# A change to a kernel

A Trainium2 kernel in Tile. Each change is traced through the code before it is run; then its result is given, and at the end why.

## The inputs

From the reference program:

~~~python
D_MODEL = 1024
BATCH = 1
SEQ = 256
DEPTH = 1
MEM_LEN = 256
POOL_WINDOWS = (2, 4, 8, 16)
POOL_GROUPS = 4
POOL_GROUP_DIM = D_MODEL // 8
POOL_DIM = POOL_GROUPS * POOL_GROUP_DIM
MLA_HEADS = 8
QK_NOPE_DIM = 128
QK_ROPE_DIM = 64
V_HEAD_DIM = 128
Q_LORA_RANK = 384
KV_LORA_RANK = 256
MLA_V_DIM = MLA_HEADS * V_HEAD_DIM
ROPE_THETA = 10000.0
Q_BLOCK = 128
XATTN_HEADS = 4
XATTN_HEAD_DIM = 128
XATTN_DIM = XATTN_HEADS * XATTN_HEAD_DIM
N_BRANCHES = 3
IN_SPLIT_SIZES = (POOL_DIM, Q_LORA_RANK, KV_LORA_RANK, QK_ROPE_DIM, XATTN_DIM, N_BRANCHES * D_MODEL)
D_IN = sum(IN_SPLIT_SIZES)
N_GROUPS = 4
EXPERTS_PER_GROUP = 8
N_EXPERTS = N_GROUPS * EXPERTS_PER_GROUP
TOP_K = 2
D_EXPERT = D_MODEL // 4
MOE_BLOCK = 128
RMS_EPS = 1e-6
NEG_INF = -1e30
N_HEADS = 16
HEAD_DIM = D_MODEL // N_HEADS
N_MIXERS = 2
CHUNK = 64
LEFT_CHUNKS = 8
BAND = (LEFT_CHUNKS + 1) * CHUNK
REL_CLIP = 128
N_REL = (CHUNK - 1) + REL_CLIP + 1
N_A_LAYERS = (DEPTH + N_MIXERS - 1) // N_MIXERS
def setup_inputs(seed=0):
    out = dict(first_inputs(seed))
    for name, value in second_inputs(seed + 1).items():
        if name != "x":
            out[name + "_2"] = value
    return out
def setup_inputs(seed=0):
    import zlib
    import numpy as np
    out = dict(_drawn_inputs(seed))
    spreads = {}
    factors = {'gate_b': 3.337,
     'mem_norm_g': 2.777,
     'b_router_group': 8.0,
     'b_router_expert': 2.71,
     'g_post_mix_2': 3.501,
     'g_pre_ffn_2': 3.595,
     'g_post_ffn_2': 4.84}
    for name, (base, spread) in spreads.items():
        noise = np.random.default_rng([zlib.crc32(name.encode()), seed]).standard_normal(out[name].shape)
        drawn = base * np.exp(spread * noise) if base else spread * noise
        out[name] = __import__('jax').numpy.asarray(drawn.astype(out[name].dtype))
    for name, factor in factors.items():
        out[name] = (out[name] * factor).astype(out[name].dtype)
    return out
~~~

## The kernel

This version passes the check below. Parts that the changes do not touch are left out, as marked.

~~~python
import math
from collections import deque
from contextlib import ExitStack
import numpy as np
import concourse.bass as bass
import concourse.tile as tile
from concourse import mybir
from concourse.bass import ds
from concourse._compat import with_exitstack
F32 = mybir.dt.float32
F32R = mybir.dt.float32r
BF = mybir.dt.bfloat16
I32 = mybir.dt.int32
AF = mybir.ActivationFunctionType
OP = mybir.AluOpType
AX = mybir.AxisListType.X
EPS = 1e-6
NEG = -1.0e30
CAP = 32
C_ID, C_IOTA, C_IOT0, C_INVF, C_MASK, C_LST, C_END = 0, 128, 160, 192, 224, 352, 480
GAINS = [("mix_norm_g", 1024), ("q_norm_g", 384), ("kv_norm_g", 256), ("mem_norm_g", 1024),
         ("ffn_norm_g", 1024), ("final_norm_g", 1024), ("g_pre_mix_2", 1024), ("g_post_mix_2", 1024),
         ("g_pre_ffn_2", 1024), ("g_post_ffn_2", 1024), ("b_router_group", 4), ("b_router_expert", 32)]
G_OFF = {}
# ... lines 25 to 28 left out
G_LEN = _o
def _chunk_list():
    r = np.arange
    c = [("kv", "w_in", 0, 8, r(896, 1152)), ("q0", "w_in", 0, 8, r(512, 768)),
# ... lines 33 to 35 left out
         ("uqn0", "w_uq", 0, 3, np.concatenate([h * 192 + r(128) for h in range(0, 4)])),
         ("uqn1", "w_uq", 0, 3, np.concatenate([h * 192 + r(128) for h in range(4, 8)])),
         ("mk0", "w_mem_kv", 0, 8, r(0, 256)), ("mk1", "w_mem_kv", 0, 8, r(256, 512)),
         ("xq0", "w_in", 0, 8, r(1216, 1472)), ("xq1", "w_in", 0, 8, r(1472, 1728)),
         ("u0", "w_in", 0, 8, r(0, 256)), ("u1", "w_in", 0, 8, r(256, 512)),
         ("mv0", "w_mem_kv", 0, 8, r(512, 768)), ("mv1", "w_mem_kv", 0, 8, r(768, 1024))]
    def gate(i, j):
        return [(f"ga{i}_{j}", "w_in", 0, 8, 1728 + i * 1024 + j * 256 + r(256))]
    c += gate(0, 0)
    for i, (n, src, kt) in enumerate((("brp", "w_br_pool", 4), ("brm", "w_br_mla", 8), ("brx", "w_br_mem", 4))):
        for j in range(4):
            if i < 2 or j < 3:
                c += gate(i + (j == 3), (j + 1) % 4)
            c += [(f"{n}{j}", src, 0, kt, j * 256 + r(256))]
# ... lines 50 to 53 left out
    def qkv(n, g):
        return [(f"b{n}{g}", "w_qkv_2", 0, 8, "qkv".index(n) * 1024 + g * 256 + r(256))]
    for g in range(4):
        c += qkv("k", g) + qkv("q", g) + qkv("v", g)
    for g in range(4):
        c += [(f"bo{g}", "w_o_2", g * 256, 2, r(1024))]
    for i in range(12):
        if i < 11:
# ... lines 62 to 76 left out
C_LEN = _o
# ... lines 78 to 82 left out
    c[:, C_LST:C_LST + 128] = i[:, None] < i[None, :]
    c[:, C_IOTA:C_IOTA + 32] = np.arange(1, 33)
    c[:, C_IOT0:C_IOT0 + 32] = np.arange(32)
    c[:, C_INVF:C_INVF + 32] = (1.0 / (10000.0 ** (np.arange(0, 64, 2) / 64.0))).astype(np.float32)
    s = np.arange(256)
    pool = np.zeros((128, 4, 384), np.float32)
    for g, w in enumerate((2, 4, 8, 16)):
        d = s[None, :] - s[:, None]
        a = np.where((d >= 0) & (d < w), 1.0 / np.minimum(s + 1, w)[None, :], 0.0) - (d == 0)
        pool[:, g, :256] = a[:128]
        pool[:, g, 256:] = a[128:, 128:]
    return c, pool.reshape(128, 1536)
def layout(I):
    f = lambda n: np.ascontiguousarray(np.asarray(I[n]))
    W = {n: f(n)[0] for n in ("w_in", "w_uq", "w_uk", "w_uv", "w_mem_kv", "w_br_pool", "w_br_mla", "w_br_mem", "w_out",
                              "w_qkv_2", "w_o_2", "w_gate_2", "w_up_2", "w_down_2")}
    wd = np.empty(C_LEN, np.float32)
    for name, src, k0, kt, cols in CHUNKS:
        o, n, i, m = C_OFF[name]
        a = W[src][k0:k0 + kt * 128][:, cols].reshape(kt, 128, len(cols)).transpose(1, 0, 2)
        wd[o:o + 128 * n * m].reshape(128, m, n)[:, i] = a.reshape(128, n)
    turned = lambda n: np.ascontiguousarray(f(n)[0].reshape(256, 8, 128).transpose(2, 1, 0).reshape(128, 2048))
    c, pool = _constants()
    gb = f("gate_b")[0].reshape(3, 8, 128).transpose(2, 0, 1).reshape(128, 24)
    psc = f("pool_scale")[0].reshape(4, 128).T
    gmx, gme = (f(n)[0].reshape(8, 128).T for n in ("mix_norm_g", "mem_norm_g"))
    q, k = np.arange(128)[:, None], np.arange(128)[None, :]
    rb = f("rel_bias_2")[0]
    diag = rb[:, np.clip(q - k, -63, 128) + 63]
    diag = np.where((q < 64) & (k >= 64), np.float32(NEG), diag)
    off = rb[:, np.clip(q + 128 - k, -63, 128) + 63]
    bias = np.stack([off, diag], axis=2)
    return {
        "x": f("x")[0], "xT": turned("x"), "memT": turned("mem"),
        "pos": np.ascontiguousarray(f("positions")[0].reshape(2, 128).T),
        "wd": wd, "cst": c, "cpool": pool,
        "vecs": np.ascontiguousarray(np.concatenate([gb, psc, gmx, gme], axis=1)),
        "gains": np.concatenate([f(n).reshape(-1) for n, _ in GAINS]),
        "poolw": np.ascontiguousarray(f("pool_w")[0].transpose(1, 0, 2).reshape(128, 512)),
        "wr": np.ascontiguousarray(np.concatenate([f("w_router_group")[0], f("w_router_expert")[0]], axis=1).reshape(128, 288)),
        "bias": np.ascontiguousarray(bias.transpose(1, 0, 2, 3).reshape(128, 4096)),
        "weg": f("w_gate_e")[0], "weu": f("w_up_e")[0], "wed": f("w_down_e")[0],
    }
def body(ctx, tc, I, out, dbg=None, until=None, cfg=None):
    nc = tc.nc
    cfg = dict(dict(ia=0, ip=3, iw=(1, 3), io=2, s8=23, s4=2, s2=3, x1=2, s1=5, sm=16, la=2, la1=4, la2=2, la4=3, e2=2, e4=2, e5=4, laq=1, lq=(0, 1), lak=2, lav=2, warm=14, la3=(4, 5), dm=(17, 16, 12), d0=6, d1=3, d2=13, d3=14, at3=(1,0), db=14, d4=5, wide=2,
                    slow={"fg0", "fu0", "uqn1"}, native=set() | {f"eu{2 * i + 1}" for i in range(16)}), **(cfg or {}))
    dbg = dbg or {}
    SB = ctx.enter_context(tc.tile_pool(name="sb", bufs=1))
    PS = ctx.enter_context(tc.tile_pool(name="ps", bufs=8, space=bass.MemoryType.PSUM))
    ctx.enter_context(tc.manual_schedule())
    cnt = [0]
    def nm(s):
        cnt[0] += 1
        return f"{s}_{cnt[0]}"
    def slots(tag):
        def new(shape, dt=F32, name=tag):
            return SB.tile(shape, dt, tag=tag, bufs=cfg[tag], name=nm(name))
        return new
    s8, s4, s2, s1, sm = (slots(t) for t in ("s8", "s4", "s2", "s1", "sm"))
    def keep(shape, dt=F32, name="k"):
        n = nm(name)
        return SB.tile(shape, dt, tag=n, bufs=1, name=n)
    def bank(shape, dt=F32, name="ps"):
        return PS.tile(shape, dt, tag="ps", bufs=8, name=nm(name))
    def dump(name, t):
        if name in dbg:
            nc.gpsimd.dma_start(dbg[name], t)
    act, dve, pe, pool = nc.scalar, nc.vector, nc.tensor, nc.gpsimd
    def copy(eng, o, i):
        if eng is act:
            act.activation(o, i, AF.Copy)
        else:
            dve.tensor_copy(o, i)
    def split(hi, lo, src):
        act.activation(hi, src, AF.Copy)
        dve.tensor_sub(lo, src, hi.bitcast(F32))
    LAST = {f"ed{e}": None for e in range(28, 32)}
    bias = {}
    def load_bias(g, eng):
        bias[g] = s4([128, 4, 256], name="bias")
        eng.dma_start(bias[g].rearrange("p h k -> p (h k)"), I["bias"][:, 1024 * g:1024 * g + 1024])
    BY_K = {"kv", "q0", "q1", "mv0", "mv1", "u0", "u1", "bv0", "bv1", "bv2", "bv3", "fg0", "fu0"}
    class Stream:
        def __init__(self, items):
            self.items, self.raw, self.parts = items, {}, {}
            self.units, self.first = [], []
            for c, (n, ap, shape) in enumerate(items):
                self.first.append(len(self.units))
                whole = n[0] == "e" or n in cfg["native"] or int(np.prod(shape[1:])) <= 1024
                self.units += [(c, h, 1 if whole else 2) for h in range(1 if whole else 2)]
            self.nl = self.nu = self.i = 0
            self.depth, self.la, self.later = cfg["d0"], cfg["la"], None
        def load(self, pieces=1):
            n, ap, shape = self.items[self.nl]
# ... lines 178 to 197 left out
        def conv(self):
# ... lines 199 to 204 left out
            if nh == 2:
                if n in BY_K:
                    src = src[:, h * kt // 2:(h + 1) * kt // 2]
                else:
                    src = src[:, :, h * (w // kt) // 2:(h + 1) * (w // kt) // 2]
            if n[0] == "e" or n in cfg["native"]:
                self.parts[self.nu] = (src,)
            else:
# ... lines 213 to 215 left out
                act.activation(hi, src, AF.Copy)
                slow = n in cfg["slow"]
                if slow:
                    second = lambda: pool.tensor_tensor(out=lo, in0=src, in1=hi.bitcast(F32), op=OP.subtract)
                else:
                    second = lambda: dve.tensor_sub(lo, src, hi.bitcast(F32))
                if self.later is None or slow:
                    second()
                else:
                    self.later.append(second)
                self.parts[self.nu] = hi, lo
            if h == nh - 1:
                self.raw.pop(c)
            self.nu += 1
            while self.nl < min(c + 1 + self.depth, len(self.items)):
                self.load()
        def upto(self, n):
            while self.nu < min(n, len(self.units)):
                self.conv()
        def early(self, n):
            self.later = later = []
            self.upto(self.first[self.i + n])
            self.later = None
            return lambda: [f() for f in later]
        def halves(self, name):
            assert self.items[self.i][0] == name, (self.items[self.i][0], name)
            u = self.first[self.i]
            for h in range(self.units[u][2]):
                self.upto(u + h + 1 + self.la)
                yield self.parts.pop(u + h)
            self.i += 1
        def next(self, name):
            assert self.items[self.i][0] == name, (self.items[self.i][0], name)
            u = self.first[self.i]
            n = self.units[u][2]
            self.upto(u + n + self.la)
            self.i += 1
            return [self.parts.pop(u + h) for h in range(n)]
    def dense(cs):
        r = []
        for n, _, _, kt, cols in cs:
            o, w, i, m = C_OFF[n]
            r.append((n, I["wd"][o:o + 128 * w * m].rearrange("(p n) -> p n", p=128), (128, kt, len(cols))))
        return r
    def expert(n, e):
        j = 2 if n == "wed" else 8
        return [(f"e{n[2]}{e}", I[n][e].rearrange("(p j) f -> p (j f)", j=j), (128, j, 2048 // j))]
# ... lines 263 to 268 left out
    W = Stream(items)
    def wide_row(name, t, eng):
        o, w = G_OFF[name]
        eng.dma_start(t, bass.AP(tensor=I["gains"].tensor, offset=I["gains"].offset + o, ap=[[0, 128], [1, w]]))
    def gain(name, eng=pool, t=None):
        t = s4([128, G_OFF[name][1]], name="g") if t is None else t
        wide_row(name, t, eng)
        return t
    def rsqrt(m, r=None):
        n = m.shape[-1]
        t, y = sm([128, n]), sm([128, n])
        r = sm([128, n]) if r is None else r
        dve.tensor_scalar(r.bitcast(I32), m.bitcast(I32), -0.5, 0x5F3759DF, op0=OP.mult, op1=OP.add)
        dve.tensor_mul(t, r, r)
        dve.tensor_mul(y, t, m)
        dve.scalar_tensor_tensor(y, y, -10.0 / 3, y, op0=OP.add, op1=OP.mult)
        dve.scalar_tensor_tensor(r, y, 5.0, r, op0=OP.add, op1=OP.mult)
        dve.tensor_mul(t, r, r)
        dve.scalar_tensor_tensor(t, t, -27.0 / 1024, m, op0=OP.mult, op1=OP.mult)
        dve.scalar_tensor_tensor(r, t, 0.5625, r, op0=OP.add, op1=OP.mult)
        return r
    def rstd(ss, d):
        m = sm([128, ss.shape[-1]])
        dve.tensor_scalar(m, ss, 1.0 / d, EPS, op0=OP.mult, op1=OP.add)
        return rsqrt(m)
    def square_sum(src, acc):
        w = src.shape[-1]
        j = s2([128, 1024], BF, name="junk")
        act.activation(j[:, :w], src, AF.Square, accum_out=acc)
    def transposed(src, tt, b, hi, lo, whole=None):
        take_turned(turn(src, b), tt, b, hi, lo, whole)
    def turn(src, b):
        p = bank([128, 4, 128])
        for k in range(4):
            pe.transpose(p[:, k], src[:, (4 * b + k) * 128:(4 * b + k + 1) * 128], ident)
        return p
    def take_turned(p, tt, b, hi, lo, whole=None):
        o = [t[:, 4 * b:4 * b + 4, tt * 128:tt * 128 + 128] for t in (hi, lo, whole) if t is not None]
        if whole is not None:
            copy(act, o[2], p)
            p = o[2]
        split(o[0], o[1], p)
    def pieces(w, n0, n, kt):
        if w[0][0].shape[1] == kt:
            width = w[0][0].shape[2]
            c = slice(n0 % width, n0 % width + n)
            return [tuple(t[:, :, c] for t in w[n0 // width]) + (0,)]
        return [tuple(t[:, :, n0:n0 + n] for t in p) + (i * p[0].shape[1],) for i, p in enumerate(w)]
    def mm_tok(o, x, w, tt, n0=0, first=True, last=True, part="hl"):
        kt = x[0].shape[1]
        xs = slice(tt * 128, tt * 128 + 128)
        ps = pieces(w, n0, o.shape[-1], kt)
        if "h" in part:
            for hi, lo, k0 in ps:
                for k in range(hi.shape[1]):
                    pe.matmul(o, x[0][:, k0 + k, xs], hi[:, k], start=first and k0 + k == 0, stop=False)
                    pe.matmul(o, x[1][:, k0 + k, xs], hi[:, k], start=False, stop=False)
        if "l" in part:
            for hi, lo, k0 in ps:
                for k in range(hi.shape[1]):
                    pe.matmul(o, x[0][:, k0 + k, xs], lo[:, k], start=False, stop=last and k0 + k == kt - 1)
    def mm_col(o, x, w, b):
        kt = x[0].shape[1]
        (hi, lo, _), = pieces(w, b * 128, 128, kt)
        for k in range(kt):
            pe.matmul(o, hi[:, k], x[0][:, k], start=k == 0, stop=False)
            pe.matmul(o, hi[:, k], x[1][:, k], start=False, stop=False)
        for k in range(kt):
            pe.matmul(o, lo[:, k], x[0][:, k], start=False, stop=k == kt - 1)
    def col_chunk(name, x):
        p = bank([128, 2, 256])
        b = 0
        for w in W.halves(name):
            for i in range(w[0].shape[2] // 128):
                mm_col(p[:, b], x, [w], i)
                b += 1
        return p
    def tok_chunk(name, x):
        w = W.next(name)
        p = bank([128, 2, w[0][0].shape[2]])
        for tt in range(2):
            mm_tok(p[:, tt], x, w, tt)
        return p
    def accumulators():
        return [[bank([128, 512], name="acc") for _ in range(2)] for _ in range(2)]
    def k_part(w, acc, x, tt, first, last):
        for n in range(2):
            mm_tok(acc[tt][n], x, w, tt, n * 512, first, last)
    def k_chunk(name, acc, x, first, last):
        for n, w in enumerate(W.halves(name)):
            for tt in range(2):
                mm_tok(acc[tt][n], x, [w], tt, 0, first, last)
    cst, tri = keep([128, C_MASK], name="cst"), s1([128, 2, 128], name="tri")
    vecs = keep([128, 44], name="vecs")
    pos = keep([128, 2], I32, name="pos")
    X, mr = s8([128, 2, 1024], name="x"), s8([128, 8, 256], name="mr")
    g_qkv = s4([128, 640], name="g_qkv")
    g_q, g_kv = g_qkv[:, 0:384], g_qkv[:, 384:640]
    xr = s8([128, 8, 256], name="xr")
# ... lines 368 to 372 left out
    for tt in range(2):
# ... lines 374 to 383 left out
    nc.sync.dma_start(mr.rearrange("p k t -> p (k t)"), I["memT"])
    for _ in range(cfg["d0"] - 6):
        W.load()
    ident = cst[:, C_ID:C_ID + 128]
    mask = tri[:, 0]
    iota1 = cst[:, C_IOTA:C_IOTA + 32]
    def row_factors(r, eng=act):
        p = bank([128, 256])
        for tt in range(2):
            pe.matmul(p[:, tt * 128:tt * 128 + 128], r[:, tt:tt + 1].to_broadcast([128, 128]), ident, start=True, stop=True)
        t = s1([128, 256], name="rows")
        copy(eng, t, p)
        return t
    ss, mx = sm([128, 2]), keep([128, 2], name="mx")
    eps1 = keep([128, 1], name="eps")
    pool.memset(eps1, EPS)
    act.activation(ss[:, 0:1], eps1, AF.Copy)
    t, p = s1([128, 512], BF, name="warm"), bank([128, 512], name="warm")
    dve.memset(t, 1.0)
    for _ in range(cfg["warm"]):
        pe.matmul(p, t[:, 0:128], t, start=True, stop=True)
    p_kv = [bank([128, 256]) for _ in range(2)]
    hT = s8([128, 8, 256], F32R, name="hT"), s8([128, 8, 256], F32R, name="hT")
    W.la = 0
    def x_parts(k0):
        for k in range(k0, k0 + 4):
            g = vecs[:, 28 + k:29 + k]
            act.activation(hT[0][:, k], xr[:, k], AF.Copy, scale=g)
            dve.scalar_tensor_tensor(hT[1][:, k], xr[:, k], g, hT[0][:, k].bitcast(F32), op0=OP.mult, op1=OP.subtract)
    x_parts(0)
    w = W.next("kv")
    x_parts(4)
    for i, (hi, lo) in enumerate(w):
        for b in (hi, lo):
            for k in range(4 * i, 4 * i + 4):
                for a in range(2 if b is hi else 1):
                    for tt in range(2):
                        pe.matmul(p_kv[tt], hT[a][:, k, tt * 128:tt * 128 + 128], b[:, k % 4],
                                  start=(k, a) == (0, 0) and b is hi, stop=k == 7 and b is lo)
    cs = s2([128, 2, 2, 64], name="cs")
    cc, sn = cs[:, 0], cs[:, 1]
    posf = sm([128, 2])
    pool.tensor_copy(posf, pos)
    ang, kq, kh, kl, rr, wrap, part_c = [t[:, i] for t in (s1([128, 4, 2, 32], name="rope") for _ in range(2)) for i in range(4)][:7]
    MAGIC, PI = 12582912.0, 3.1415925
    for tt in range(2):
# ... lines 430 to 449 left out
    pool.tensor_scalar(r2, r2, PI, -PI, op0=OP.min, op1=OP.max)
    ssl, ssq = sm([128, 2]), sm([128, 2, 2])
    w = W.next("q0")
    for tt in range(2):
        square_sum(X[:, tt], ss[:, tt:tt + 1])
    for tt in range(2):
        square_sum(p_kv[tt], ssl[:, tt:tt + 1])
    dve.tensor_scalar(mx, ss, 1.0 / 1024, EPS, op0=OP.mult, op1=OP.add)
    W.la = cfg["la"]
    def latent_rstd(ss, d):
        dve.tensor_scalar(ss, ss, 1.0 / d, None, op0=OP.mult)
        dve.scalar_tensor_tensor(ss, mx, EPS, ss, op0=OP.mult, op1=OP.add)
        return rsqrt(ss)
    rl = latent_rstd(ssl, 256)
    ckv, cq = s2([128, 2, 256], name="ckv"), s4([128, 2, 384], name="cq")
    for tt in range(2):
# ... lines 466 to 468 left out
        for tt in range(2):
# ... lines 470 to 473 left out
    def latent(src, k0, kn, dst):
        p = bank([128, 2, 256])
        for k in range(kn):
            for tt in range(2):
                pe.transpose(p[:, k, tt * 128:tt * 128 + 128], src[:, tt, (k0 + k) * 128:(k0 + k + 1) * 128], ident)
        split(dst[0][:, k0:k0 + kn], dst[1][:, k0:k0 + kn], p[:, :kn])
    W.la = cfg["laq"]
# ... lines 481 to 483 left out
        for tt in range(2):
# ... lines 485 to 489 left out
    for tt in range(2):
# ... lines 491 to 494 left out
    for tt in range(2):
# ... lines 496 to 506 left out
    V = s8([128, 2, 1024], name="v")
    W.la = cfg["lav"]
    w = W.next("uv")
    W.la = cfg["la1"]
    for tt in range(2):
# ... lines 512 to 522 left out
    KVM = s8([128, 2, 1024], name="kvm")
    kmT = KVM[:, 0].rearrange("p (a b) -> p a b", a=4)
    VM = KVM[:, 1].rearrange("p (a b) -> p a b", a=2)
    def memk(i, p):
        dve.tensor_mul(kmT[:, 2 * i:2 * i + 2], p, rm_rows[:, None, :].to_broadcast([128, 2, 256]))
    def memv(i):
        p = tok_chunk(f"mv{i}", memT)
        for tt in range(2):
            act.activation(VM[:, tt, 256 * i:256 * i + 256], p[:, tt], AF.Copy, scale=rm[:, tt:tt + 1])
    def rope(o, src, tt, nh):
        t = s2([128, 8, 64], name="rt")[:, :nh]
        dve.tensor_mul(o, src, cc[:, tt, None, :].to_broadcast([128, nh, 64]))
        dve.tensor_mul(t[:, :, 0:32], src[:, :, 32:64], sn[:, tt, None, 0:32].to_broadcast([128, nh, 32]))
        dve.tensor_mul(t[:, :, 32:64], src[:, :, 0:32], sn[:, tt, None, 32:64].to_broadcast([128, nh, 32]))
        dve.tensor_add(o, o, t)
# ... lines 538 to 553 left out
    for tt in range(2):
# ... lines 555 to 557 left out
    QR = s8([128, 2, 1024], name="qr")
# ... lines 559 to 561 left out
    for tt in range(2):
# ... lines 563 to 571 left out
    W.depth = cfg["d1"]
    qnT = s8([128, 8, 256], name="qnT")
    def uqn(g):
        w = W.next(f"uqn{g}")
        for b in range(2):
            p = bank([128, 2, 256])
            for i in range(2):
                mm_col(p[:, i], cqT, w, 2 * b + i)
            copy(act, qnT[:, 4 * g + 2 * b:4 * g + 2 * b + 2], p)
# ... lines 581 to 584 left out
    for tt in range(2):
# ... lines 586 to 601 left out
    def soft_max(s, nh, scale, src=None):
        src = s if src is None else src
        mx, nx, su, rc = sm([128, 4]), sm([128, 4]), sm([128, 4]), sm([128, 4])
        dve.tensor_reduce(mx[:, :nh], src, axis=AX, op=OP.max)
        dve.tensor_scalar(nx[:, :nh], mx[:, :nh], -scale, None, op0=OP.mult)
        for h in range(nh):
            act.activation(s[:, h], src[:, h], AF.Exp, bias=nx[:, h:h + 1], scale=scale, accum_out=su[:, h:h + 1])
        return s, nh, su, rc
    def soft_div(s, nh, su, rc):
        dve.reciprocal(rc[:, :nh], su[:, :nh])
        for h in range(nh):
            dve.tensor_scalar(s[:, h], s[:, h], rc[:, h:h + 1], None, op0=OP.mult)
    class Heads:
        def __init__(self, g, pairs, score, mask_fn, scale, value, take):
            self.g, self.pairs, self.score, self.mask_fn = g, pairs, score, mask_fn
            self.scale, self.value, self.take = scale, value, take
            self.at = {h: (i, j) for i, hs in enumerate(pairs) for j, h in enumerate(hs)}
        def scores(self):
            self.p1 = [bank([128, 2, 256]) for _ in self.pairs]
            self.p0 = [bank([128, 2, 128]) for _ in self.pairs]
            for p, qt, n in ((self.p1, 1, 256), (self.p0, 0, 128)):
                for j in range(2):
                    for i, hs in enumerate(self.pairs):
                        self.score(p[i][:, j], 4 * self.g + hs[j], qt, n)
            t = s8([128, 3, 512], name="s")
            self.s1 = [t[:, i].rearrange("p (a b) -> p a b", a=2) for i in range(2)]
            self.s0 = t[:, 2].rearrange("p (a b) -> p a b", a=4)
        def soft(self):
            self.st = []
            for i in range(2):
                self.mask_fn(self.s1[i], self.p1[i], [4 * self.g + h for h in self.pairs[i]], 1)
                self.st.append(soft_max(self.s1[i], 2, self.scale))
            for k, hs in enumerate(self.pairs):
                self.mask_fn(self.s0[:, 2 * k:2 * k + 2], self.p0[k], [4 * self.g + h for h in hs], 0)
            self.st.append(soft_max(self.s0, 4, self.scale))
        def div(self):
            for st in self.st:
                soft_div(*st)
        def turn(self):
            self.pt = s8([128, 4, 384], name="pT")
            for h in range(4):
                b, j = self.at[h]
                pt = bank([128, 384])
                pe.transpose(pt[:, 128:256], self.s1[b][:, j, 0:128], ident)
                pe.transpose(pt[:, 256:384], self.s1[b][:, j, 128:256], ident)
                pe.transpose(pt[:, 0:128], self.s0[:, 2 * b + j], ident)
                copy(act if h % 2 else dve, self.pt[:, h], pt)
        def outputs(self):
            for i in range(2):
                po = bank([128, 2, 256])
                for h in (2 * i, 2 * i + 1):
                    self.value(po, 4 * self.g + h, self.pt[:, h])
                self.take(2 * self.g + i, po)
    def score_mla(o, h, qt, n):
        qs = slice(qt * 128, qt * 128 + 128)
        pe.matmul(o, qnT[:, h, qs], knT[:, h, 0:n], start=True, stop=False)
        pe.matmul(o, qrT[:, h // 2, qs], krT[:, h % 2, 0:n], start=False, stop=True)
    def mask_mla(s, p, hs, qt):
        if qt:
            copy(act, s[:, :, 0:128], p[:, :, 0:128])
        k = slice(128 * qt, 128 * qt + 128)
        dve.tensor_add(s[:, :, k], p[:, :, k], mask[:, None, :].to_broadcast([128, 2, 128]))
    def value_mla(po, h, pt):
        o = po[:, h % 2]
        vs = slice(h * 128, h * 128 + 128)
        pe.matmul(o, V[:, 0, vs], pt[:, 0:256], start=True, stop=False)
        pe.matmul(o[:, 128:256], V[:, 1, vs], pt[:, 256:384], start=False, stop=True)
    def take_mla(i, po):
        split(yT["mla"][0][:, 2 * i:2 * i + 2], yT["mla"][1][:, 2 * i:2 * i + 2], po)
    yT = {"mla": tuple(s8([128, 8, 256], F32R, name="mla") for _ in range(2))}
    XU = s8([128, 2, 1024], name="xu")
    xqT = XU[:, 0].rearrange("p (a b) -> p a b", a=4)
    u = XU[:, 1].rearrange("p (a b) -> p a b", a=2)
    def xq(i):
        dve.tensor_mul(xqT[:, 2 * i:2 * i + 2], col_chunk(f"xq{i}", hT), rx_rows[:, None, :].to_broadcast([128, 2, 256]))
    def up(i):
        p = tok_chunk(f"u{i}", hT)
        for tt in range(2):
            act.activation(u[:, tt, 256 * i:256 * i + 256], p[:, tt], AF.Copy, scale=rx[:, tt:tt + 1])
    gate = {}
    def gates(i, j):
        p = col_chunk(f"ga{i}_{j}", hT)
        gate[i, j] = t = s2([128, 2, 256], name="gate")
        dve.tensor_mul(t, p, rx_rows[:, None, :].to_broadcast([128, 2, 256]))
        for b in range(2):
            c = i * 8 + 2 * j + b
            act.activation(t[:, b], t[:, b], AF.Tanh, bias=hb[:, c:c + 1], scale=0.5)
# ... lines 689 to 704 left out
    A = [Heads(g, ((0, 1), (2, 3)), score_mla, mask_mla, 192 ** -0.5, value_mla, take_mla) for g in range(2)]
# ... lines 706 to 766 left out
    W.depth, W.la = cfg["d2"], cfg["la2"]
# ... lines 768 to 786 left out
    BIG = 3.0e38
    L = keep([128, 2, 40], name="L")
# ... lines 789 to 812 left out
    H = s8([128, 2, 1024], name="h2")
    ssx = sm([128, 2, 2])
    XG = [s4([128, 8, 128], name="xg") for _ in range(2)]
# ... lines 816 to 818 left out
    def seed(tt, n):
        acc2.append(bank([128, 512], name="acc"))
        pe.matmul(acc2[-1], ident, X1[:, tt, n * 512:n * 512 + 512], start=True, stop=False)
    def x1(tt, n):
        s = slice(n * 512, n * 512 + 512)
        dve.tensor_add(X1[:, tt, s], X1[:, tt, s], acc[tt][n])
        square_sum(X1[:, tt, s], ssx[:, tt, n:n + 1])
    def turn_x1(tt, b):
        p = bank([128, 4, 128])
        for k in range(4):
            pe.transpose(p[:, k], xj[tt][:, 4 * b + k], ident)
        return p
# ... lines 831 to 847 left out
    p_l = [bank([128, 36], name="logits") for _ in range(2)]
    dump("x1", X1)
    if until == "x1":
        return
    for tt in range(2):
# ... lines 853 to 857 left out
    for tt in range(2):
        act.activation(H[:, tt], X1[:, tt], AF.Copy, scale=r[:, tt:tt + 1])
    for tt in range(2):
        dve.scalar_tensor_tensor(L[:, tt, 0:4], p_l[tt][:, 0:4], r[:, tt:tt + 1], rb[:, 0:4], op0=OP.mult, op1=OP.add)
        dve.scalar_tensor_tensor(L[:, tt, 8:40], p_l[tt][:, 4:36], r[:, tt:tt + 1], rb[:, 4:36], op0=OP.mult, op1=OP.add)
    t = s1([128, 4, 64], name="router")
    em, er, ex = (t[:, i].rearrange("p (a b) -> p a b", a=2) for i in range(3))
    mg, me, eg, pen = (t[:, 3, 16 * i:16 * i + 16].rearrange("p (a b) -> p a b", a=2) for i in range(4))
    pen = pen[:, :, 0:4]
    for tt in range(2):
        dve.max(mg[:, tt], L[:, tt, 0:8])
    dve.tensor_copy(rpg[:, :, 0:1], mg[:, :, 0:1])
    for tt in range(2):
        dve.match_replace(eg[:, tt], rpg[:, tt], L[:, tt, 0:8], BIG)
    dve.tensor_scalar(pen, eg[:, :, 0:4], 0.5 * BIG, NEG, op0=OP.is_lt, op1=OP.mult)
    for tt in range(2):
        dve.tensor_add(em[:, tt].rearrange("p (g e) -> p g e", g=4), L[:, tt, 8:40].rearrange("p (g e) -> p g e", g=4),
                       pen[:, tt, :, None].to_broadcast([128, 4, 8]))
    for tt in range(2):
        dve.max(me[:, tt], em[:, tt])
    dve.tensor_copy(rpe[:, :, 0:2], me[:, :, 0:2])
    for tt in range(2):
        dve.match_replace(er[:, tt], rpe[:, tt], em[:, tt], BIG)
    M = keep([128, 2, 32], BF, name="M")
# ... lines 882 to 892 left out
    OH = {}
    def onehot(q):
        t = s1([128, 2, 4, 32], name="oh")
        for tt in range(2):
            dve.tensor_tensor(out=t[:, tt], in0=rk[:, tt, 4 * q:4 * q + 4, None].to_broadcast([128, 4, 32]),
                              in1=iota1[:, None, :].to_broadcast([128, 4, 32]), op=OP.is_equal)
        OH[q] = t
    onehot(0)
    def gather(q):
        hj = [H[:, tt].rearrange("p (q j) -> p j q", j=8) for tt in range(2)]
        for b in range(2):
            p = bank([128, 4, 128], name="gat")
            for k in range(4):
                for tt in range(2):
                    pe.matmul(p[:, k], hj[tt][:, 4 * b + k], OH[q][:, tt].rearrange("p e s -> p (e s)"), start=tt == 0, stop=tt == 1)
            if b:
                dve.tensor_mul(XG[q % 2][:, 4:8], p, gcol[:, 4:8, None].to_broadcast([128, 4, 128]))
            else:
                for k in range(4):
                    act.activation(XG[q % 2][:, k], p[:, k], AF.Copy, scale=gcol[:, k:k + 1])
    nm1 = sm([128, 2, 2])
    sg, s12 = sm([128, 2]), sm([128, 2])
    dve.tensor_scalar(nm1[:, :, 0], mg[:, :, 0], -1.0, None, op0=OP.mult)
    dve.tensor_scalar(nm1[:, :, 1], me[:, :, 0], -1.0, None, op0=OP.mult)
    jg = sm([128, 4])
    for tt in range(2):
        act.activation(jg, L[:, tt, 0:4], AF.Exp, bias=nm1[:, tt, 0:1], accum_out=sg[:, tt:tt + 1])
# ... lines 920 to 925 left out
    for tt in range(2):
        dve.tensor_scalar(Wt[:, tt], ex[:, tt], s12[:, tt:tt + 1], None, op0=OP.mult)
    dve.scalar_tensor_tensor(Wov, rk, float(CAP), Wt, op0=OP.is_gt, op1=OP.mult)
    most, mosti = sm([128, 1]), keep([128, 1], I32, name="mosti")
    dve.tensor_reduce(most, p_r[:, 2], axis=AX, op=OP.max)
    dve.tensor_copy(mosti, most)
    dump("L", L); dump("Wt", Wt); dump("rk", rk)
    def overflow():
        hT = XG[1]
        a, fw = s1([128, 2, 128], name="fa"), [s2([128, 256], name="fw") for _ in range(2)]
        gb, pw = [bank([128, 128]) for _ in range(2)], bank([128, 512])
        ec, wc, ws = keep([128, 1], name="ec"), sm([128, 1]), keep([128, 32], name="ws")
        for tt in range(2):
            hj = H[:, tt].rearrange("p (q j) -> p j q", j=8)
# ... lines 940 to 964 left out
    def guard():
        rv = nc.values_load(mosti[0:1, 0:1], min_val=0, max_val=256)
        with tc.If(rv > CAP):
            overflow()
    W.la, W.depth = 0, cfg["dm"][0]
    W.upto(W.first[W.i] + 1)
    gather(0)
    PT, G = {}, {}
    def combine_weights(q):
        p = bank([128, 256], name="ptp")
        o = OH.pop(q)
        for tt in range(2):
            t = s1([128, 4, 32], name="ohw")
            pool.tensor_tensor(out=t, in0=o[:, tt], in1=Wt[:, tt, 4 * q:4 * q + 4, None].to_broadcast([128, 4, 32]),
                               op=OP.mult)
            pe.transpose(p[:, tt * 128:tt * 128 + 128], t.rearrange("p e s -> p (e s)"), ident)
        PT[q] = s1([128, 256], name="pt")
        copy(act, PT[q], p)
    def gate_up(q, n, width):
        if n == "g":
            G[q] = bank([128, 2, 256], name="gu")
        for e0 in range(0, 4, width):
            w = {e: W.next(f"e{n}{4 * q + e}")[0][0] for e in range(e0, e0 + width)}
            for k in range(8):
                for e in w:
                    s = slice(32 * e, 32 * e + 32)
                    pe.matmul(G[q][s, int(n == "u")], XG[q % 2][:, k, s], w[e][:, k], start=k == 0, stop=k == 7)
    def act_mul(q):
        g = G.pop(q)
        sl, a = s1([128, 256], name="silu"), s1([128, 2, 128], name="act")
        act.activation(sl, g[:, 0], AF.Silu)
        dve.tensor_mul(a, sl.rearrange("p (q j) -> p j q", j=2), g[:, 1].rearrange("p (q j) -> p j q", j=2))
        return a
    def act_T(q, a):
        t = bank([128, 2, 128], name="aT")
        for j in range(2):
            pe.transpose(t[:, j], a[:, j], ident)
        G[q] = s1([128, 2, 128], name="at")
        copy(act, G[q], t)
    def down(q, w, y, c=0, n=512):
        for j in range(2):
            for e in w:
                s = slice(32 * e, 32 * e + 32)
                pe.matmul(y[s, :n], G[q][:, j, s], w[e][:, j, c:c + n], start=j == 0, stop=j == 1)
    def take_down(q, y, eng, c=0, n=512):
        copy(eng, Y[:, q % 2, c:c + n], y[:, :n])
    def combine(q, c=0, n=512, tts=(0, 1)):
        for tt in tts:
            pe.matmul(acc[tt][c // 512][:, c % 512:c % 512 + n], PT[q][:, tt * 128:tt * 128 + 128], Y[:, q % 2, c:c + n],
                      start=False, stop=q == 7 and (c + n) % 512 == 0)
    for q in range(8):
        W.depth = cfg["dm"][min(q, len(cfg["dm"]) - 1)]
        width = 4 if q < cfg["wide"] else 2
        gate_up(q, "g", width)
        if q < 7:
# ... lines 1020 to 1024 left out
        if q == 5:
            GG = s8([128, 2, 1024], name="gg")
# ... lines 1027 to 1029 left out
        if q == 7:
            W.depth = cfg["d4"]
        a = act_mul(q)
        if q:
# ... lines 1034 to 1047 left out
        else:
            Y = s8([128, 2, 1024], name="Y")
# ... lines 1050 to 1052 left out
        for e0 in range(0, 4, width):
            w = {e: W.next(f"ed{4 * q + e}")[0][0] for e in range(e0, e0 + width)}
            down(q, w, y[0])
            if q < 7:
# ... lines 1057 to 1060 left out
    XF, XP = s8([128, 2, 1024], name="x2g"), s8([128, 2, 1024], name="x2gg")
    sa, sb = sm([128, 2, 2]), sm([128, 2, 2])
    hT = s8([128, 8, 256], F32R, name="hT"), s8([128, 8, 256], F32R, name="hT")
    def xp(tt, n):
        s = slice(n * 512, n * 512 + 512)
        dve.tensor_mul(XP[:, tt, s], acc[tt][n], g_fp[:, s])
    combine(7)
    for tt in range(2):
# ... lines 1069 to 1075 left out
    take_down(7, y, dve, 768, 256)
    pt.append(turn(XP[:, 1], 0))
    hl = [[t[:, 4 * b:4 * b + 4, tt * 128:tt * 128 + 128] for t in hT] for b in range(2) for tt in range(2)]
    for tt in range(2):
# ... lines 1080 to 1082 left out
    for tt in range(2):
# ... lines 1084 to 1086 left out
    for tt in range(2):
# ... lines 1088 to 1090 left out
    for tt in range(2):
        square_sum(acc[tt][1], sa[:, tt, 1:2])
    if "x2" in dbg:
        for tt in range(2):
            for n in range(2):
                t = s2([128, 512], name="dbg")
                copy(act, t, acc[tt][n])
                nc.gpsimd.dma_start(dbg["x2"][:, tt, n * 512:n * 512 + 512], t)
    if until == "x2":
        return
    second_k()
    W.la = cfg["la4"]
    second = W.early(cfg["e2"])
    second()
    for tt in range(2):
# ... lines 1106 to 1109 left out
    def factors_2():
        s, m = sm([128, 2, 2]), sm([128, 2, 2])
        dve.tensor_add(s[:, 0], sa[:, :, 0], sa[:, :, 1])
        dve.tensor_add(s[:, 1], sb[:, :, 0], sb[:, :, 1])
        dve.tensor_scalar(m[:, 0], s[:, 0], 1.0 / 1024, EPS, op0=OP.mult, op1=OP.add)
        dve.tensor_scalar(m[:, 1], s[:, 1], 1.0 / 1024, None, op0=OP.mult)
        dve.scalar_tensor_tensor(m[:, 1], m[:, 0], EPS, m[:, 1], op0=OP.mult, op1=OP.add)
        r = rsqrt(m.rearrange("p a b -> p (a b)"), keep([128, 4], name="r2"))
        r8 = keep([128, 2], name="r8")
        dve.tensor_scalar(r8, r[:, 2:4], 0.125, None, op0=OP.mult)
        return r[:, 0:2], r[:, 2:4], r8
    oT = s8([128, 8, 256], F32R, name="oT"), s8([128, 8, 256], F32R, name="oT")
    KQV = {}
    def proj(n, g):
        if n == "k":
            KQV[g] = s8([128, 3, 2, 256], name="kqv")
        return tok_chunk(f"bv{g}", hT) if n == "v" else col_chunk(f"b{n}{g}", hT)
    def take(n, g, p):
        o = KQV[g][:, "kqv".index(n)]
        if n == "k":
            dve.tensor_mul(o, p, r12_rows[:, None, :].to_broadcast([128, 2, 256]))
        elif n == "q":
            copy(act, o, p)
        else:
            for tt in range(2):
                act.activation(o[:, tt], p[:, tt], AF.Copy, scale=r12[:, tt:tt + 1])
    def score_2(o, h, qt, n):
        b = 64 * (h % 2)
        t, i = KQV[h // 4], (h % 4) // 2
        pe.matmul(o, t[b:b + 64, 1, i, qt * 128:qt * 128 + 128], t[b:b + 64, 0, i, 0:n], start=True, stop=True)
    def mask_2(s, p, hs, qt):
        for i, h in enumerate(hs):
            dve.scalar_tensor_tensor(s[:, i], p[:, i], r8[:, qt:qt + 1], bias[h // 4][:, h % 4, 128 - 128 * qt:256],
                                     op0=OP.mult, op1=OP.add)
    def value_2(po, h, pt):
        b = 64 * (h % 2)
        v = KQV[h // 4][:, 2]
        vs = slice((h % 4) * 64, (h % 4) * 64 + 64)
        o = po[b:b + 64, 0]
        pe.matmul(o, v[:, 0, vs], pt[:, 0:256], start=True, stop=False)
        pe.matmul(o[:, 128:256], v[:, 1, vs], pt[:, 256:384], start=False, stop=True)
    def take_2(i, po):
        split(oT[0][:, i], oT[1][:, i], po[:, 0])
    def wo2(g, tt, w):
        k_part(w, acc2, tuple(t[:, 2 * g:2 * g + 2] for t in oT), tt, g == 0, g == 3)
    A = [Heads(g, ((0, 2), (1, 3)), score_2, mask_2, 1.0, value_2, take_2) for g in range(4)]
    second = W.early(1 + cfg["e2"])
    p = {"k": proj("k", 0)}
    r1, r12, r8 = factors_2()
    second()
    second = W.early(1 + cfg["e2"])
    p["q"] = proj("q", 0)
    r12_rows = row_factors(r12)
    for n in "kq":
        take(n, 0, p[n])
    second()
    take("v", 0, proj("v", 0))
    X3 = XF
    for tt in range(2):
        act.activation(X3[:, tt], XF[:, tt], AF.Copy, scale=r1[:, tt:tt + 1])
    dump("x3", X3)
    for g in range(3):
        A[g].scores()
        A[g].soft()
        if g < 2:
            load_bias(g + 2, act)
        take("k", g + 1, proj("k", g + 1))
        take("q", g + 1, proj("q", g + 1))
        A[g].div()
        take("v", g + 1, proj("v", g + 1))
        A[g].turn()
        A[g].outputs()
    A[3].scores()
    A[3].soft()
    GG = s8([128, 2, 1024], name="gg")
    g_po, g_pf = gain("g_post_mix_2", t=GG[:, 0]), gain("g_pre_ffn_2", t=GG[:, 1])
    acc2 = accumulators()
    for g in range(2):
        w = W.next(f"bo{g}")
        for tt in range(2):
            wo2(g, tt, w)
    A[3].div()
    w = [W.next("bo2")]
    wo2(2, 0, w[0])
    A[3].turn()
    A[3].outputs()
    w.append(W.next("bo3"))
    def square_sums(acc, n, ss=None):
        ss = sm([128, 2]) if ss is None else ss
        square_sum(acc[n], ss[:, n:n + 1])
        return ss
    def post_rstd(ss, eps, r):
        m = sm([128, 1])
        dve.scalar_tensor_tensor(m, ss[:, 0:1], 1.0 / 1024, eps, op0=OP.mult, op1=OP.add)
        dve.scalar_tensor_tensor(m, ss[:, 1:2], 1.0 / 1024, m, op0=OP.mult, op1=OP.add)
        return rsqrt(m, r)
    XP, X4 = s8([128, 2, 1024], name="x4g"), s8([128, 2, 1024], name="x4")
    hT = s8([128, 8, 256], F32R, name="hT"), s8([128, 8, 256], F32R, name="hT")
    r, ss4, m4, r4 = keep([128, 2]), sm([128, 2, 2]), keep([128, 2]), keep([128, 2])
    def x4_mul(tt, n):
        s = slice(n * 512, n * 512 + 512)
        dve.tensor_mul(X4[:, tt, s], acc2[tt][n], g_po[:, s])
    def x4(tt, ss):
        post_rstd(ss, eps1, r[:, tt:tt + 1])
        for n in range(2):
            s = slice(n * 512, n * 512 + 512)
            dve.scalar_tensor_tensor(X4[:, tt, s], X4[:, tt, s], r[:, tt:tt + 1], X3[:, tt, s], op0=OP.mult, op1=OP.add)
            dve.tensor_mul(XP[:, tt, s], X4[:, tt, s], g_pf[:, s])
    def x4_rstd(tt):
        m = m4[:, tt:tt + 1]
        for n in range(2):
            square_sum(X4[:, tt, n * 512:n * 512 + 512], ss4[:, tt, n:n + 1])
        dve.scalar_tensor_tensor(m, ss4[:, tt, 0:1], 1.0 / 1024, eps1, op0=OP.mult, op1=OP.add)
        dve.scalar_tensor_tensor(m, ss4[:, tt, 1:2], 1.0 / 1024, m, op0=OP.mult, op1=OP.add)
        rsqrt(m, r4[:, tt:tt + 1])
    wo2(3, 0, w[1])
    ss = square_sums(acc2[0], 1, square_sums(acc2[0], 0))
    for n in range(2):
        x4_mul(0, n)
    x4(0, ss)
    wo2(2, 1, w[0])
    wo2(3, 1, w[1])
    pt = [turn(XP[:, 0], b) for b in range(2)]
    ss = square_sums(acc2[1], 0)
    for b in range(2):
        x4_mul(1, b)
        take_turned(pt[b], 0, b, *hT)
    x4(1, square_sums(acc2[1], 1, ss))
    second = W.early(cfg["e5"])
    w = [W.next("fg0"), W.next("fu0")]
    pg, pu = bank([128, 2, 256]), bank([128, 2, 256])
    mm_tok(pg[:, 0], hT, w[0], 0)
    mm_tok(pu[:, 0], hT, w[1], 0)
    for b in range(2):
        transposed(XP[:, 1], 1, b, *hT)
    x4_rstd(0)
    mm_tok(pg[:, 1], hT, w[0], 1)
    x4_rstd(1)
    second()
    mm_tok(pu[:, 1], hT, w[1], 1)
    dump("x4", X4)
    g_pf2 = gain("g_post_ffn_2")
    FA = {}
    for i in range(12):
        if i < 11:
            if i % 2 == 0:
                fa = s8([128, 2, 2, 2, 256], F32R, name="fa")
            f = fa[:, i % 2]
            FA[i] = f[:, 0], f[:, 1]
            sg = s2([128, 2, 256], name="sg")
            if i == 0:
                for tt in range(2):
                    act.activation(sg[:, tt], pg[:, tt], AF.Silu, scale=r4[:, tt:tt + 1])
                dve.tensor_mul(sg, sg, pu)
            else:
                pg = col_chunk(f"fg{i}", hT)
                if i == 1:
                    r4_rows = row_factors(r4)
                dve.tensor_mul(sg, pg, r4_rows[:, None, :].to_broadcast([128, 2, 256]))
                act.activation(sg, sg, AF.Silu)
                if i == 1:
                    p = bank([128, 2, 256])
                    for b in range(2):
                        for tt in range(2):
                            pe.transpose(p[:, b, tt * 128:tt * 128 + 128], sg0[:, tt, b * 128:b * 128 + 128], ident)
                    split(*FA[0], p)
                pu = col_chunk(f"fu{i}", hT)
                dve.tensor_mul(sg, sg, pu)
                split(f[:, 0], f[:, 1], sg)
            sg0 = sg
        if i == 0:
            acc3 = accumulators()
        elif i < 10:
            k_chunk(f"fd{i - 1}", acc3, FA.pop(i - 1), i == 1, False)
    O = s8([128, 2, 1024], name="o")
    w = [W.next(f"fd{i}") for i in (9, 10)]
    dve.tensor_scalar(m4, m4, EPS, None, op0=OP.mult)
    for tt in range(2):
        for i in range(2):
            k_part(w[i], acc3, FA[9 + i], tt, False, i == 1)
        ss = square_sums(acc3[tt], 1, square_sums(acc3[tt], 0))
        for n in range(2):
            s = slice(n * 512, n * 512 + 512)
            if (tt, n) == (1, 1):
                act.activation(O[:, tt, s], acc3[tt][n], AF.Copy)
                pool.tensor_tensor(out=O[:, tt, s], in0=O[:, tt, s], in1=g_pf2[:, s], op=OP.mult)
            else:
# ... lines 1297 to 1302 left out
def kernel(**inputs):
# ... lines 1304 to 1307 left out
    I = {n: nc.dram_tensor(f"in_{n}_dram", a.shape, mybir.dt.from_np(a.dtype), kind="ExternalInput").ap()
         for n, a in arrays.items()}
    out = nc.dram_tensor("out_0_dram", (256, 1024), F32, kind="ExternalOutput").ap()
# ... lines 1311 to 1316 left out
~~~

## The check

Each version is built for the chip and then run in the instruction-level simulator with its race detector on. The run must end, and the outputs must be finite and agree with the reference within bounds. A version can fail by a data race, a semaphore race, a deadlock, NaN or inf, wrong values, a read of memory that it has not written, or a refusal by the build. The simulator fills memory that was never written with NaN and refuses most reads of bytes that still belong to an earlier tile. Tile gives a tile its slot at its first write; tiles of one tag take their slots in the order in which the code first writes them, while other ready work may be reordered; a deadlock over slots is found when the kernel is built. The race detector takes semaphore waits and drains, with what follows from them, as order. Queue order serves between TensorE's matmuls and transposes, except in the row-tile case below; on another engine it does not order a compute instruction's write after an earlier compute instruction's read, whatever the distance. It also counts as data races, when nothing orders them, two engines on one PSUM bank and 32-partition quadrant, reads included; two matmuls from different row tiles of one tiling mode into one bank and quadrant; and two Pool instructions in which different Q7 cores both read or both write the same 16 partitions, the cores being counted from each operand's start partition. A wait on an engine's compute instruction covers its earlier compute instructions. Most reads of SBUF or PSUM bytes last written under another tensor's name are refused, padding included.

## Change 1, to the kernel above

~~~diff
--- before.py
+++ after.py
@@ -125,8 +125,8 @@
     }
 def body(ctx, tc, I, out, dbg=None, until=None, cfg=None):
     nc = tc.nc
-    cfg = dict(dict(ia=0, ip=3, iw=(1, 3), io=2, s8=23, s4=2, s2=3, x1=2, s1=5, sm=16, la=2, la1=4, la2=2, la4=3, e2=2, e4=2, e5=4, laq=1, lq=(0, 1), lak=2, lav=2, warm=14, la3=(4, 5), dm=(17, 16, 12), d0=6, d1=3, d2=13, d3=14, at3=(1,0), db=14, d4=5, wide=2,
-                    slow={"fg0", "fu0", "uqn1"}, native=set() | {f"eu{2 * i + 1}" for i in range(16)}), **(cfg or {}))
+    cfg = dict(dict(ia=0, ip=3, iw=(1, 3), io=2, s8=23, s4=2, s2=3, x1=2, s1=5, sm=16, la=2, la1=4, la2=2, la4=3, e2=2, e4=2, e5=4, laq=1, lq=(0, 1), lak=2, lav=2, warm=14, la3=(4, 5), dm=(17, 16, 12), d0=6, d1=3, d2=13, d3=14, at3=(1,0), db=14, d4=5, d5=3, wide=2,
+                    slow={"uqn1"}, native=set() | {f"eu{2 * i + 1}" for i in range(16)}), **(cfg or {}))
     dbg = dbg or {}
     SB = ctx.enter_context(tc.tile_pool(name="sb", bufs=1))
     PS = ctx.enter_context(tc.tile_pool(name="ps", bufs=8, space=bass.MemoryType.PSUM))
@@ -1169,6 +1169,8 @@
         act.activation(X3[:, tt], XF[:, tt], AF.Copy, scale=r1[:, tt:tt + 1])
     dump("x3", X3)
     for g in range(3):
+        if g == 1:
+            W.depth = cfg["d5"]
         A[g].scores()
         A[g].soft()
         if g < 2:
@@ -1181,19 +1183,19 @@
         A[g].outputs()
     A[3].scores()
     A[3].soft()
+    A[3].div()
     GG = s8([128, 2, 1024], name="gg")
     g_po, g_pf = gain("g_post_mix_2", t=GG[:, 0]), gain("g_pre_ffn_2", t=GG[:, 1])
     acc2 = accumulators()
-    for g in range(2):
-        w = W.next(f"bo{g}")
-        for tt in range(2):
-            wo2(g, tt, w)
-    A[3].div()
-    w = [W.next("bo2")]
-    wo2(2, 0, w[0])
+    w = {0: W.next("bo0")}
+    for tt in range(2):
+        wo2(0, tt, w[0])
+    for g in (1, 2):
+        w[g] = W.next(f"bo{g}")
+        wo2(g, 0, w[g])
     A[3].turn()
     A[3].outputs()
-    w.append(W.next("bo3"))
+    w[3] = W.next("bo3")
     def square_sums(acc, n, ss=None):
         ss = sm([128, 2]) if ss is None else ss
         square_sum(acc[n], ss[:, n:n + 1])
@@ -1222,13 +1224,13 @@
         dve.scalar_tensor_tensor(m, ss4[:, tt, 0:1], 1.0 / 1024, eps1, op0=OP.mult, op1=OP.add)
         dve.scalar_tensor_tensor(m, ss4[:, tt, 1:2], 1.0 / 1024, m, op0=OP.mult, op1=OP.add)
         rsqrt(m, r4[:, tt:tt + 1])
-    wo2(3, 0, w[1])
+    wo2(3, 0, w[3])
     ss = square_sums(acc2[0], 1, square_sums(acc2[0], 0))
     for n in range(2):
         x4_mul(0, n)
     x4(0, ss)
-    wo2(2, 1, w[0])
-    wo2(3, 1, w[1])
+    for g in (1, 2, 3):
+        wo2(g, 1, w[g])
     pt = [turn(XP[:, 0], b) for b in range(2)]
     ss = square_sums(acc2[1], 0)
     for b in range(2):
~~~

### Trace

**Step 1. The hunks, in order.**
- `cfg`: adds `d5=3` and cuts `slow` from `{"fg0", "fu0", "uqn1"}` to `{"uqn1"}`. It touches which engine writes `lo` for fg0 and fu0, and when.
- `if g == 1: W.depth = cfg["d5"]`: prefetch depth of the weight stream, hence raw tiles of tag `s8`.
- `A[3].div()` moves ahead of `GG`, and the output projection is reordered: both tokens of bo0, then token 0 of bo1 and bo2. Touches `acc2` (4 banks), `oT`, and the stream's parts in `w`.
- `w` becomes a dict, with `w[3] = W.next("bo3")`.
- `wo2(3, 0, w[3])`, then `for g in (1, 2, 3): wo2(g, 1, w[g])`: bo1 to bo3 are held for token 1.

**Step 2. Smaller depth.** Can `conv` find no raw tile? The loop `while self.nl < min(c + 1 + self.depth, ...)` keeps three chunks loaded past c. On the switch from `d4=5` (unless an unprinted line changes it) `nl` is already further ahead, so loading pauses and then resumes. Chunk c+1 is always loaded. The lines of `load` are partly left out, but a depth of 3 never starves the visible loop.

**Step 3. Slots of `s8` (23).** Do the held bo parts run the tag out? The allocation in `conv` is left out; by size, a half of 1024 columns with hi and lo takes 8 KiB, so one `s8` slot per unit is assumed. `W.next("bo3")` with `la4=3` converts bo3, both halves of fg0 and the first half of fu0. Parts then held: bo1 2, bo2 2, bo3 2, fg0 2, fu0 1, which is 9. Raw tiles: fu0 plus three, which is 4. Others: X3, two `oT`, GG, which is 4, since `s`, `pT` and KQV[3] end with `A[3].outputs()`. That is 17; `XP`, `X4` and two `hT` bring 21. On this assumption it fits in 23, so no slot deadlock appears.

**Step 4. Moved division.** `A[3].div()` follows `A[3].soft()` and precedes `A[3].turn()`, which reads the divided scores. The `su` values come from `soft_max`. Moving it up shortens the life of `su`. Tile orders the VectorE writes before the transposes.

**Step 5. Accumulation groups.** Is a bank's first matmul still the one with `start`? `wo2` passes `g == 0` and `g == 3`. Token 0 runs g = 0, 1, 2, 3; token 1 runs g = 0, then 1, 2, 3. Each `acc2[tt][n]` is a whole bank of its own, so the Trainium skill's rule on PSUM, that a first matmul clears the bits of its bank and quadrants, does not let one group clear another's. Four accumulators plus four `pt` banks from `A[3].turn()` make 8; `po` takes banks that the copies release.

**Step 6. Inputs of the early `wo2`.** `wo2(1, 0)` reads `oT[:, 2:4]` and `wo2(2, 0)` reads `oT[:, 4:6]`; `take_2` writes these from `A[1].outputs()` and `A[2].outputs()`, both in the loop before. `wo2(3, ...)` comes after `A[3].outputs()`. The names and keys 0 to 3 of `w` are all set before use.

**Step 7. The shortened `slow` set.** In `conv` the flag does two things. It picks `pool.tensor_tensor` instead of `dve.tensor_sub`, and it decides timing: `if self.later is None or slow: second()`, otherwise `self.later.append(second)`. So dropping fg0 and fu0 allows their `lo` to be deferred. Are any of their units converted while `later` is a list?

Each of these chunks is (128, 8, 256), 2048 elements per partition, not native, so two units. The order bo3, fg0, fu0 follows from the assertion in `next`. Let bo3's first unit be u. `W.next("bo3")` runs `upto(u + 2 + 3)`, with `la` at `la4=3` by the printed lines. It covers bo3 h0, h1, fg0 h0, h1 and fu0 h0. The unit fu0 h1 is number u + 5, one past the bound. All five were converted with `later` None, so their `lo` parts are written at once.

**Step 8. The unit fu0 h1.** Next comes `second = W.early(cfg["e5"])`, with `e5=4`. `self.i` is now fg0, so the call runs up to `first[i + 4]`, which includes fu0 h1 and the two chunks after it. `later` is a list here and `slow` is now false for fu0. For fu0 h1 the stream emits `act.activation(hi, src, AF.Copy)`, appends the `dve.tensor_sub(lo, ...)` closure, and stores `self.parts[self.nu] = hi, lo`.

Then `w = [W.next("fg0"), W.next("fu0")]` finds every unit converted and hands out the pair whose `lo` has no writer yet. Is there a use before the deferred call? The order of the lines is:
- `mm_tok(pg[:, 0], hT, w[0], 0)`: fg0 only, both `lo` written.
- `mm_tok(pu[:, 0], hT, w[1], 0)`: fu0, with the default `part="hl"`.
- `transposed(...)`, `x4_rstd(0)`, `mm_tok(pg[:, 1], ...)`, `x4_rstd(1)`.
- `second()`.

**Step 9. What the matmul reads.** fu0 is in `BY_K`, so each half is [128, 4, 256] and `kt` is 8. `pieces` takes its second branch and returns both halves, with k0 = 0 and 4. The `"l"` loop issues `pe.matmul(o, x[0][:, k0 + k, xs], lo[:, k], ...)` for k0 = 4, k = 0 to 3. That reads `lo` of fu0 h1 while its only writer is still an uncalled closure. Tile tracks dependencies in trace order, so it sees the later `tensor_sub` as a write after this read and cannot hold the matmul for it.

In the version before, fu0 in `slow` made the Pool subtraction run immediately, so this deferral was closed. It no longer is.

**Step 10. How it shows.** The lines that allocate `hi` and `lo` are left out. If they share one tile, its slot starts at the `hi` write and the `lo` bytes still belong to an earlier tile or were never written; the simulator refuses that read. If `lo` is a separate tile, it is read before any first write, which is the same fault, possibly caught at build. The wrong bytes would otherwise reach `pu[:, 0]`, but the refusal comes first.

**Step 11. The other deferred units.** The `lo` parts of fg1 and the next chunk are read in the loop over i, after `second()`. Those stay in order, as does `mm_tok(pu[:, 1], ...)`.

**Step 12. Weighing.** The reordered projection, the depth and the moved division hold on the printed lines. The read of fu0's second `lo` before `second()` is fixed by program order and holds on every schedule. The forecast is a refused read of memory not yet written under that tile; a refusal during the build is the smaller alternative.

Verdict before the run: it reads memory that it has not written, or goes out of bounds (chance of passing: 4 in 100).

### Result

The version read memory that it had not written, or went out of bounds.

~~~text
RuntimeError: Attempt to read data for sbuf tensor hilo_850_6016 (id: 617) accessed memory that's potentially conflicting with
  - kqv_767_5496 (line 140, 
~~~

## Trying a fix

Steps 8 to 10 found it: hilo_850 (id 617) is likely fu0's second half, whose unwritten lo bytes still belong to kqv_767. The message is cut after "line 140,". The deferred subtraction must precede the first pu product; moving second() keeps fu0 off Pool.

~~~diff
--- before.py
+++ after.py
@@ -1242,4 +1242,5 @@
     pg, pu = bank([128, 2, 256]), bank([128, 2, 256])
     mm_tok(pg[:, 0], hT, w[0], 0)
+    second()
     mm_tok(pu[:, 0], hT, w[1], 0)
     for b in range(2):
@@ -1248,5 +1249,4 @@
     mm_tok(pg[:, 1], hT, w[0], 1)
     x4_rstd(1)
-    second()
     mm_tok(pu[:, 1], hT, w[1], 1)
     dump("x4", X4)
~~~

All deferred subtractions are now traced before any fu0 product, so the matmul waits for lo. The hi writes, weight loads and slot requests keep their order. The new risk is VectorE order: subtractions for the following chunks now precede the token 1 splits and x4_rstd, and could wait on a slot held by later work. ScalarE already had those hi writes ahead of the splits, so a new deadlock is unlikely; a hidden numerical or race fault remains possible. Chance of passing: 88 in 100.

The patched version passed the check.

The pass confirms that the early read was the fault, though not which tile `hilo_850` was. The patched version was not run on a chip. The patch cures it: each deferred `lo` is written before the first `fu0` product, with `fu0` still off Pool. It gives up deferring the next chunks' subtractions past that product and the token 1 splits. Converting the second half of `fu0` before `W.early(cfg["e5"])` would also write its `lo` at once.

## Why change 1 failed

The deciding rule, that most reads of bytes that still belong to an earlier tile are refused, comes from the check; the order comes from the code. Before the change, `fu0` in `slow` made `conv` write its `lo` at once, even while `later` was a list. A chip would be harmed too (not run): the matmul precedes its only writer in program order, so stale bits enter `pu`.

The trace in hindsight. The forecast was right, and by the right cause. Steps 7 and 8 decided it: the bound stops one unit short of the second half of `fu0`, and `early` then converts it with its `lo` deferred. Step 3 words one point wrongly: the lookahead of `W.next("bo1")` and `W.next("bo2")` had already converted both halves of `bo3` and the first of `fg0`, so `W.next("bo3")` itself converts only the second half of `fg0` and the first of `fu0`. Its totals of 9, 17 and 21 are unaffected, but they stop before the units that `W.early(cfg["e5"])` adds.

Step 3 assumed one `s8` slot per unit, and step 10 left open whether `hi` and `lo` share a tile; both rested on left-out lines. The tile name in the message makes a shared tile likely. The failing version reached a read in the simulator, so no slot deadlock had stopped its build. The patched version keeps the depth, the moved division and the reordered projection of steps 2 and 4 to 6, and its pass bears them out together, none of them alone.

To carry over. When a change takes a chunk out of a set that forces its work to run at once, count which units the lookahead has already converted when deferral starts, and check that no consumer is issued before the deferred writes are called.
